# A change to a kernel

A Trainium2 kernel in Tile. Each change is traced through the code before it is run; then its result is given, and at the end why.

## The inputs

From the reference program:

~~~python
D_MODEL = 2048
BATCH = 1
SEQ = 256
DEPTH = 1
GRID_W = 64
CTX_LEN = 256
HEAD_DIM = 128
N_HEADS = D_MODEL // HEAD_DIM
N_KV_HEADS = N_HEADS // 4
WINDOW = 128
BLOCK = 128
C_CONV = D_MODEL
CONV_K = 31
FFN_HIDDEN = -(-8 * D_MODEL // (3 * 256)) * 256
ROPE_BASE = 10000.0
ALPHA = (2.0 * DEPTH) ** 0.25
BETA = (8.0 * DEPTH) ** -0.25
EPS = 1e-6
NEG_INF = -1e30
Q_COLS = N_HEADS * HEAD_DIM
KV_COLS = N_KV_HEADS * HEAD_DIM
OFF_K = Q_COLS
OFF_V = OFF_K + KV_COLS
OFF_GLU = OFF_V + KV_COLS
OFF_GATE = OFF_GLU + 2 * C_CONV
IN_COLS = OFF_GATE + 2 * D_MODEL
kernel_name = 'hybrid_gqa_conformer_dit_layer'
_first_inputs = setup_inputs
_narrow_inputs = setup_inputs
~~~

The reference program's inputs, by name, type and shape:

~~~text
x: float32 [1, 256, 2048]
c: float32 [1, 2048]
ctx: float32 [1, 256, 2048]
c_ctx: float32 [2048]
w_mod: float32 [1, 2048, 12288]
b_mod: float32 [1, 12288]
w_in: float32 [1, 2048, 11264]
attn_sink: float32 [1, 16]
conv_w: float32 [1, 31, 2048]
conv_b: float32 [1, 2048]
conv_norm_g: float32 [1, 2048]
conv_norm_b: float32 [1, 2048]
w_attn_proj: float32 [1, 2048, 2048]
w_conv_proj: float32 [1, 2048, 2048]
w_out: float32 [1, 2048, 2048]
ln1_g: float32 [1, 2048]
ln1_b: float32 [1, 2048]
w_ffn_in: float32 [1, 2048, 11264]
w_ffn_out: float32 [1, 5632, 2048]
ln2_g: float32 [1, 2048]
ln2_b: float32 [1, 2048]
~~~

## The kernel

This version passes the check below. Parts that the changes do not touch are left out, as marked.

~~~python
from contextlib import ExitStack
import numpy as np
import concourse.bass as bass
import concourse.tile as tile
from concourse import mybir
from concourse._compat import with_exitstack
F32 = mybir.dt.float32
F32R = mybir.dt.float32r
AF = mybir.ActivationFunctionType
OP = mybir.AluOpType
AX = mybir.AxisListType
ET = mybir.EngineType
PSUM = bass.MemoryType.PSUM
P = 128
SEQ = 256
D = 2048
KT = D // P
H = 16
HKV = 4
G = H // HKV
DH = 128
NK = 512
FF = 5632
NF = FF // P
TAPS = 31
PAD = TAPS // 2
GRID_W = 64
ALPHA = 2.0 ** 0.25
EPS = 1e-6
NEG = -1e30
SCALE = DH ** -0.5
OFF_K = H * DH
OFF_V = OFF_K + HKV * DH
OFF_A = OFF_V + HKV * DH
# ... lines 35 to 45 stand in the diff
    c = np.zeros((P, 1028), np.float32)
    c[:, 0:128] = np.eye(P, dtype=np.float32)
    t = np.arange(SEQ)
    n = DH // 4
    inv = (np.float32(10000.0) ** (-np.arange(n, dtype=np.float32) / np.float32(n))).astype(np.float32)
    pos = np.stack([t // GRID_W, t % GRID_W], 1).astype(np.float32)
    ang = pos[:, :, None] * inv
# ... lines 53 to 68 left out
def layer(ctx, tc, x, c, cx, c_ctx, w_mod, b_mod, w_in, attn_sink, conv_w, conv_b, conv_norm_g, conv_norm_b,
          w_attn_proj, w_conv_proj, w_out, ln1_g, ln1_b, w_ffn_in, w_ffn_out, ln2_g, ln2_b, consts, out):
    nc = tc.nc
    pe, act, dve, sp = nc.tensor, nc.scalar, nc.vector, nc.sync
    cp = ctx.enter_context(tc.tile_pool(name="cp", bufs=1))
    sb = ctx.enter_context(tc.tile_pool(name="sb", bufs=1))
    pp = ctx.enter_context(tc.tile_pool(name="pp", bufs=1, space=PSUM))
    ctx.enter_context(tc.manual_schedule(engines={ET.PE, ET.SP}))
    def t16(shape, name, dt=F32):
        return sb.tile(shape, dt, name=name, tag="t16", bufs=7)
    def t8(shape, name, dt=F32):
        return sb.tile(shape, dt, name=name, tag="t8", bufs=2)
    def sg(name, shape=(P, 512), dt=F32):
        return sb.tile(list(shape), dt, name=name, tag="sg", bufs=6)
    def small(n, name):
        return sb.tile([P, n], F32, name=name, tag="small" + name, bufs=2)
    def mm(name):
        return pp.tile([P, 512], F32, name=name, tag="mm", bufs=4)
    def aux(name):
        return pp.tile([P, 512], F32, name=name, tag="aux", bufs=2)
    def big(name):
        return pp.tile([P, 2, 512], F32, name=name, tag="big", bufs=1)
    flip = [0, True]
    def copy(o, i):
        flip[0] ^= 1
        if flip[0] or not flip[1]:
            act.activation(o, i, AF.Copy)
        else:
            dve.tensor_copy(o, i)
    def hi_lo(hi, lo, src):
        act.activation(hi, src, AF.Copy)
        dve.tensor_sub(lo, src, hi.bitcast(F32))
    cst = cp.tile([P, 1028], F32, name="cst")
    ident = cst[:, 0:128]
    ones = cst[:, 896:1024]
    sel = cst[:, 1024:1026]
# ... lines 105 to 125 left out
    vT = cp.tile([P, 112], F32, name="vT")
    cwT = cp.tile([P, 496], F32, name="cwT")
    csil = cp.tile([P, KT, 32], F32, name="csil")
    ones_d = cp.tile([P, P], F32, name="ones_d")
    shv = cp.tile([P, KT, 2], F32, name="shv")
    scv = cp.tile([P, KT, 2], F32, name="scv")
    mvx = cp.tile([P, 2, 2], F32, name="mvx")
    rsx = cp.tile([P, 2], F32, name="rsx")
    mvc = cp.tile([P, 2, 2], F32, name="mvc")
    rsc = cp.tile([P, 2], F32, name="rsc")
    mod2 = cp.tile([P, 2, KT], F32, name="mod2")
    AB = cp.tile([P, 2, KT], F32, name="AB")
    conv_bT, cn_gT, cn_bT, ln1_gT, ln1_bT = (vT[:, 32 + 16 * i:48 + 16 * i] for i in range(5))
    def rstd(r, var, tmp):
        dve.tensor_scalar(tmp[0], var, EPS, None, op0=OP.add)
# ... lines 141 to 145 left out
    def row_stats(xt, mv, r, name):
        st = sb.tile([P, 2, 4, 6], F32, name="st" + name, tag="st", bufs=2)
        for t in range(2):
            for q in range(4):
                dve.bn_stats(st[:, t, q, :], xt[:, t, 512 * q:512 * (q + 1)])
            dve.bn_aggr(mv[:, t, :], st[:, t])
        tm = small(4, "rs")
        rstd(r, mv[:, :, 1], (tm[:, 0:2], tm[:, 2:4]))
    units = []
    done = {}
    class Unit:
        pass
    def unit(kind, src, work, post=None, shape=(P, 4, 512)):
        u = Unit()
        u.kind, u.src, u.work, u.post, u.shape = kind, src, work, post, list(shape)
        u.after, u.keep = [], False
        units.append(u)
        return u
# ... lines 164 to 173 stand in the diff
            return
        nk, nc_ = u.shape[1:]
        h = max(1, nk // 2)
        u.hi, u.lo = [], []
        if u.keep:
            t = t16([P, 2, nk, nc_], f"hl{i}", F32R)
        for a in range(0, nk, h):
            if u.keep:
                hi, lo = t[:, 0, a:a + h], t[:, 1, a:a + h]
            else:
                hi = sb.tile([P, h, nc_], F32R, name=f"hi{i}_{a}", tag="whi", bufs=2 * SPLITS)
                lo = sb.tile([P, h, nc_], F32R, name=f"lo{i}_{a}", tag="wlo", bufs=2 * SPLITS)
            with tc.high_priority(offset=URGENT):
# ... lines 187 to 206 stand in the diff
            cs = slice(P * ct, P * ct + P)
            o = ps[ct // 2][:, 256 * (ct % 2):256 * (ct % 2) + 256]
            if True:
                k = k0 + ki
                l = last and ki == 3
                pe.matmul(o, u.hi[ki][:, cs], xh[:, k, :], start=first and ki == 0 and ct % 2 == 0, stop=False,
# ... lines 213 to 219 stand in the diff
            def work(u, q=q):
                if q == 0:
                    st["ps"] = [mm(f"{name}{i}") for i in range(2)]
                if not late:
                    mul(st["ps"], x2[0], x2[1], 4 * q, u, q == 0, q == 3)
                    return
                held.append(u)
                mul([st["ps"][0]], x2[0], x2[1], 4 * q, u, q == 0, q == 3, (0,))
                if q == 3:
# ... lines 229 to 239 stand in the diff
        def __getitem__(self, i):
            return self.v[i]
    hT, hcT, aT, yT, mT, h2T = (Lazy() for _ in range(6))
    env = {}
    def load_x(src, name):
        xt = t16([P, 2, D], name)
        for t in range(2):
            sp.dma_start(xt[:, t, :], src[P * t:P * t + P, :])
        env[name] = xt
    def norm_x(name, mv, r):
        xt = env[name]
        row_stats(xt, mv, r, name)
        for t in range(2):
            dve.tensor_scalar(xt[:, t, :], xt[:, t, :], mv[:, t, 0:1], r[:, t:t + 1], op0=OP.subtract, op1=OP.mult)
        xT = t16([P, KT, SEQ], name + "T")
        for k2 in range(KT // 2):
            ps = mm(f"{name}t{k2}").rearrange("p (k s) -> p k s", k=2)
            for i in range(2):
                for t in range(2):
                    k = 2 * k2 + i
                    pe.transpose(ps[:, i, P * t:P * t + P], xt[:, t, P * k:P * k + P], ident)
            copy(xT[:, 2 * k2:2 * k2 + 2, :], ps)
        env[name + "T"] = xT
    def vectors():
        ps = aux("cps")
        pe.transpose(ps[:, 0:32], cc, ident[0:32, 0:32])
        dve.memset(csil, 0.0)
        act.activation(csil[:, :, 0:2], ps[:, 0:32].rearrange("p (s k) -> p k s", s=2), AF.Silu)
    def vectors2():
        ps = mm("vps")
        pe.transpose(ps[:, 0:112], v1[0:112], ident[0:112, 0:112])
        dve.tensor_copy(vT, ps[:, 0:112])
        ps = mm("vps2")
        for i in range(4):
            n = 128 if i < 3 else 112
            pe.transpose(ps[:, P * i:P * i + n], v2[0:n, i, :], ident[0:n, 0:n])
# ... lines 276 to 327 stand in the diff
        cb = rope_c[:, t, :].unsqueeze(1).to_broadcast([P, G, DH])
        dve.tensor_tensor(dv, v, cb, OP.mult)
        t2 = sg("rope")
        pv = ps.rearrange("p (h a f e) -> p h a f e", h=G, a=2, f=2)
        tv = t2.rearrange("p (h a f e) -> p h a f e", h=G, a=2, f=2)
        sv = rope_s[:, t, :].rearrange("p (a f e) -> p a f e", a=2, f=2)
        for f in range(2):
            sbk = sv[:, :, f, :].unsqueeze(1).to_broadcast([P, G, 2, 32])
            dve.tensor_tensor(tv[:, :, :, f, :], pv[:, :, :, 1 - f, :], sbk, OP.mult)
        dve.tensor_add(dst, dst, t2)
    pieces = []
# ... lines 339 to 384 stand in the diff
            for t in range(2):
                ps = aux(f"kt{s}{t}").rearrange("p (h k) -> p h k", h=HKV)
                for h in range(HKV):
                    pe.transpose(ps[:, h, :], src[:, t, DH * h:DH * h + DH], ident)
                copy(env["kT"][:, :, 256 * s + P * t:256 * s + P * t + P], ps)
    def q_post(j, ps):
        if j == 0:
            s1, s2 = t16([P, 4096], "scr1"), t8([P, 2048], "scr2")
            env["p"] = s1[:, 0:2048].rearrange("p (h k) -> p h k", h=G)
            env["pT"] = s1[:, 2048:4096].rearrange("p (k q) -> p k q", k=4)
            env["qT"] = s2[:, 0:1024].rearrange("p (h s) -> p h s", h=G)
            env["qr"] = s2[:, 1024:2048].rearrange("p (t f) -> p t f", t=2)
            env["at"] = t16([P, H, SEQ], "at")
        for t in range(2):
            rope(env["qr"][:, t, :], ps[t], t)
    def q_transpose():
        for h2 in range(2):
            ps = aux("qt").rearrange("p (h s) -> p h s", h=2)
# ... lines 403 to 407 left out
    def scores(j, b, h2):
        ps = big(f"s{j}{b}{h2}")
# ... lines 410 to 412 left out
        ks = slice(P * (1 - b), P * (1 - b) + P)
# ... lines 414 to 433 left out
    def p_values(j, b):
        ps = aux("pv")
# ... lines 436 to 438 left out
        hs, qs = slice(G * j, G * j + G), slice(P * b, P * b + P)
        copy(env["at"][:, hs, qs], pv)
    def split_attn():
        aT.v = [t16([P, H, SEQ], "ahi", F32R), t16([P, H, SEQ], "alo", F32R)]
        for q in range(4):
            ks = slice(4 * q, 4 * q + 4)
            hi_lo(aT[0][:, ks, :], aT[1][:, ks, :], env["at"][:, ks, :])
    def mod_row(name, c0):
        n = [0]
        def work(u, k):
            if k == 0:
                acc = t8([P, D], name)
                env[name] = acc
# ... lines 452 to 459 stand in the diff
        return make
    def mod_bcast(name):
        acc = dst = env[name]
        for j in range(4):
            ps = aux(name + f"b{j}")
            js = slice(512 * j, 512 * j + 512)
            pe.matmul(ps, ones, acc[:, js], start=True, stop=True)
            act.activation(dst[:, js], ps, AF.Copy)
    def mod_cols(name, dst):
        acc = env[name]
        ps = aux(name + "c")
        for k in range(KT):
            pe.matmul(ps[:, k:k + 1], acc[:, P * k:P * k + P], ones[:, 0:1], start=k == 0, stop=k == KT - 1,
                      skip_group_check=True)
        dve.tensor_copy(dst, ps[:, 0:KT])
    conv_q = []
    def gt_post(j, ps):
        env[f"sg{j}"] = []
        for i in range(2):
            s = sg(f"gt{j}{i}")
            act.activation(s, ps[i], AF.Sigmoid)
            env[f"sg{j}"].append(s)
    def a_post(j, ps):
        if j == 0:
            env["y"] = t16([P, KT, SEQ], "y")
            ub = t16([P, 4096], "ub")
            env["u"] = [ub[:, 1144 * r:1144 * r + 1144].rearrange("p (k s) -> p k s", k=4) for r in range(3)]
            for r in range(3):
                dve.memset(env["u"][r][:, :, 0:PAD], 0.0)
                dve.memset(env["u"][r][:, :, PAD + SEQ:PAD + SEQ + PAD], 0.0)
        u = env["u"][j % 3]
# ... lines 491 to 512 stand in the diff
        for n in (4, 2, 1):
            dve.tensor_add(t[:, 0:n, :], t[:, 0:n, :], t[:, n:2 * n, :])
        env[name] = t
    def col_mean(name):
        ps = aux(name)[:, 0:SEQ]
        pe.matmul(ps, ones_d, env[name][:, 0, :], start=True, stop=True)
        return ps
    def conv_mean():
        y = env["y"]
        m = sg("cm", (P, SEQ))
        dve.tensor_copy(m, col_mean("ysum"))
        env["sq"] = t16([P, KT, SEQ], "sq")
        for q in range(4):
            ys = y[:, 4 * q:4 * q + 4, :]
            dve.tensor_tensor(ys, ys, m.unsqueeze(1).to_broadcast([P, 4, SEQ]), OP.subtract)
            act.activation(env["sq"][:, 4 * q:4 * q + 4, :], ys, AF.Square)
        col_sum(env["sq"], "sqsum")
    def conv_var():
# ... lines 531 to 534 left out
        yT.v = [t16([P, KT, SEQ], "yhi", F32R), t16([P, KT, SEQ], "ylo", F32R)]
        for q in range(4):
            ks = slice(4 * q, 4 * q + 4)
# ... lines 538 to 541 left out
    def ap_post(j, ps):
        if j == 0:
            env["m1"] = t16([P, KT, SEQ], "m1")
        for i in range(2):
            ks = slice(4 * j + 2 * i, 4 * j + 2 * i + 2)
            dve.tensor_tensor(env["m1"][:, ks, :].rearrange("p k s -> p (k s)"), ps[i], env[f"sga{j}"][i], OP.mult)
    def gc_post(j, ps):
        if j == 0:
            env["gc"] = t16([P, KT, SEQ], "gc")
        for i in range(2):
            ks = slice(4 * j + 2 * i, 4 * j + 2 * i + 2)
            act.activation(env["gc"][:, ks, :].rearrange("p k s -> p (k s)"), ps[i], AF.Sigmoid)
    def cp_post(j, ps):
        if j == 0:
            mT.v = [t16([P, KT, SEQ], "mhi", F32R), t16([P, KT, SEQ], "mlo", F32R)]
        for i in range(2):
            ks = slice(4 * j + 2 * i, 4 * j + 2 * i + 2)
            g = env["gc"][:, ks, :].rearrange("p k s -> p (k s)")
            m = env["m1"][:, ks, :].rearrange("p k s -> p (k s)")
            dve.tensor_tensor(g, ps[i], g, OP.mult)
            dve.tensor_add(m, m, g)
            hi_lo(mT[0][:, ks, :], mT[1][:, ks, :], env["m1"][:, ks, :])
    def reload_x():
        load_x(x, "z")
    def renorm_x():
        z = env["z"]
        for t in range(2):
            dve.tensor_scalar(z[:, t, :], z[:, t, :], mvx[:, t, 0:1], rsx[:, t:t + 1], op0=OP.subtract, op1=OP.mult)
    def residual(z, js, ps, g, t, st, q):
        tmp = sg(f"res{t}")
        dve.tensor_tensor(tmp, ps, g[:, js], OP.mult)
        dve.scalar_tensor_tensor(z[:, t, js], z[:, t, js], ALPHA, tmp, OP.mult, OP.add)
        dve.bn_stats(st[:, t, q, :], z[:, t, js])
    def wo_post(j, ps, t=None):
# ... lines 576 to 585 stand in the diff
        rstd(r, mv[:, 1:2], (tm[:, 0:1], tm[:, 1:2]))
        return mv, r
    def ln1(t):
        z = env["z"]
# ... lines 590 to 621 stand in the diff
        dve.tensor_add(AB[:, 1, :], AB[:, 1, :], mod2[:, 0, :])
    def bcast_rows(a, b, name):
        t = t16([P, 2, D], name)
        for i, s in enumerate((a, b)):
            act.dma_start(t[:, i, :], bass.AP(tensor=s.tensor, offset=s.offset, ap=[[0, P], [1, D]]))
        env[name] = t
    def x_new(t):
        z, l = env["z"], env["ln1"]
        dve.tensor_tensor(z[:, t, :], z[:, t, :], l[:, 0, :], OP.mult)
        dve.tensor_tensor(z[:, t, :], z[:, t, :], l[:, 1, :], OP.add)
    def hidden(k):
        return env["hid"][k // KT][:, k % KT, :]
    def fg_post(j, ps):
        if j == 0:
            env["hid"] = [t16([P, KT, SEQ], f"hid{i}") for i in range(3)]
        env[f"sgf{j}"] = []
        for i in range(2):
            s = sg(f"fg{j}{i}")
            act.activation(s, ps[i], AF.Silu)
            env[f"sgf{j}"].append(s)
    def fu_post(j, ps):
        for i in range(2):
            k = 4 * j + 2 * i
            o = env["hid"][k // KT][:, k % KT:k % KT + 2, :].rearrange("p k s -> p (k s)")
            dve.tensor_tensor(o, ps[i], env[f"sgf{j}"][i], OP.mult)
    def ffn_out_unit(hf, q):
        nq = NF // 2
        first, last, late = q == 0, q == nq - 1, hf == 1 and q >= nq - LATE
        k = 2 * q
        def work(u):
            if first:
                if hf == 0:
                    env["fo0"] = [[mm(f"fo0{t}{j}") for j in range(2)] for t in range(2)]
                else:
                    b = big("fo1")
                    env["fo1"] = [[b[:, 0, :], b[:, 1, :]], [aux("fo10"), aux("fo11")]]
            fo = env[f"fo{hf}"]
            if late:
                if q == nq - LATE:
                    env["hr"] = t16([P, 2, 2 * LATE, SEQ], "hrl", F32R)
                    env["held"] = []
                i = 2 * (q - nq + LATE)
                hr = [env["hr"][:, s, i:i + 2, :] for s in range(2)]
            else:
# ... lines 666 to 679 stand in the diff
        return u
    def fo_res(hf, t, j):
        if "st2" not in env:
            env["st2"] = sb.tile([P, 2, 4, 6], F32, name="st2", tag="st", bufs=2)
        jj = 2 * hf + j
# ... lines 685 to 692 stand in the diff
            dve.scalar_tensor_tensor(z[:, t, hs], z[:, t, hs], mv[:, 0:1], l[:, 0, hs], OP.subtract, OP.mult)
            dve.scalar_tensor_tensor(z[:, t, hs], z[:, t, hs], r, l[:, 1, hs], OP.mult, OP.add)
            sp.dma_start(out[P * t:P * t + P, hs], z[:, t, hs])
    rows_make = {n: mod_row(n, D * i) for n, i in (("g1", 2), ("sh2", 3), ("sc2", 4), ("g2", 5))}
    rows_left = [(n, k) for n in ("g1", "sh2", "sc2", "g2") for k in range(KT)]
    due = [0, 0, None]
    def sc2_done():
        mod_cols("sc2", mod2[:, 1, :])
# ... lines 701 to 708 stand in the diff
                units[-1].after.append(rows_done[due[2]])
            return
        if due[0] >= 100 and rows_left:
            due[0] -= 100
            n, k = rows_left.pop(0)
            rows_make[n](k)
            if k == KT - 1:
                due[1], due[2] = ROW_GAP, n
    def call(f):
# ... lines 718 to 777 stand in the diff
    glu[0].after.append(kv_finish)
    seq = qs + glu[24:] + pairs
    todo = [[] for _ in range(32)]
    for j in range(4):
        for b in range(2):
            e = 4 * j + 2 * b + 5
            todo[e + 4].append((0, p_values, (j, b)))
            for h2 in range(2):
                todo[e + h2].append((2, scores, (j, b, h2)))
                todo[e + h2 + 2].append((1, p_transpose, (h2,)))
        todo[4 * j + 4].append((3, q_transpose, ()))
    for u, t in zip(seq, todo):
# ... lines 790 to 801 stand in the diff
    ffn[16].after.append(lambda: x_new(0))
    ffn[18].after.append(lambda: x_new(1))
# ... lines 804 to 814 stand in the diff
            split += 1
        u.work(u)
        if u.post:
            u.post()
        for f in u.after:
            f()
_INS = ['x', 'c', 'ctx', 'c_ctx', 'w_mod', 'b_mod', 'w_in', 'attn_sink', 'conv_w', 'conv_b', 'conv_norm_g',
        'conv_norm_b', 'w_attn_proj', 'w_conv_proj', 'w_out', 'ln1_g', 'ln1_b', 'w_ffn_in', 'w_ffn_out', 'ln2_g',
        'ln2_b']
_OUT = (SEQ, D)
def kernel(**inputs):
# ... lines 826 to 829 left out
    for name in _INS:
# ... lines 831 to 833 left out
        args.append(nc.dram_tensor(f"in_{name}_dram", a.shape, F32, kind="ExternalInput").ap())
    arrays["consts_dram"] = constants()
    args.append(nc.dram_tensor("consts_dram", arrays["consts_dram"].shape, F32, kind="ExternalInput").ap())
    args.append(nc.dram_tensor("out_0_dram", _OUT, F32, kind="ExternalOutput").ap())
# ... lines 838 to 841 left out
~~~

## The check

Each version is built for the chip and then run in the instruction-level simulator with its race detector on. The run must end, and the outputs must be finite and agree with the reference within bounds. A version can fail by a data race, a semaphore race, a deadlock, NaN or inf, wrong values, a read of memory that it has not written, or a refusal by the build. The simulator fills memory that was never written with NaN and refuses most reads of bytes that still belong to an earlier tile. Tile gives a tile its slot at its first write; tiles of one tag take their slots in the order in which the code first writes them, while other ready work may be reordered; a deadlock over slots is found when the kernel is built. The race detector takes semaphore waits and drains, with what follows from them, as order. Queue order serves between TensorE's matmuls and transposes, except in the row-tile case below; on another engine it does not order a compute instruction's write after an earlier compute instruction's read, whatever the distance. It also counts as data races, when nothing orders them, two engines on one PSUM bank and 32-partition quadrant, reads included; two matmuls from different row tiles of one tiling mode into one bank and quadrant; and two Pool instructions in which different Q7 cores both read or both write the same 16 partitions, the cores being counted from each operand's start partition. A wait on an engine's compute instruction covers its earlier compute instructions. Most reads of SBUF or PSUM bytes last written under another tensor's name are refused, padding included.

## Change 1, to the kernel above

~~~diff
--- before.py
+++ after.py
@@ -35,11 +35,11 @@
 OFF_GT = OFF_A + D
 OFF_GA = OFF_GT + D
 OFF_GC = OFF_GA + D
-LOADS = 3
+LOADS = 4
+RAWS = 3
 SPLITS = 2
 URGENT = 2000
-BACK = 300
-GROUPS = (2, 2, 4, 4, 2, 2)
+CONV_RATE = 155
 LATE = 3
 ROW_GAP = 3
 def constants():
@@ -164,10 +164,10 @@
     def wsrc(w, k0, c0, nk=4, ncol=512):
         return w[k0 * P:(k0 + nk) * P, c0:c0 + ncol].rearrange("(k p) n -> p k n", p=P)
     def emit_load(u, i):
-        if u.kind == "call":
+        if u.kind in ("call", "f"):
             u.src()
             return
-        u.raw = sb.tile(u.shape, F32, name=f"raw{i}", tag="raw", bufs=LOADS)
+        u.raw = sb.tile(u.shape, F32, name=f"raw{i}", tag="raw", bufs=RAWS)
         sp.dma_start(u.raw, u.src)
     def emit_split(u, i):
         if u.kind != "w":
@@ -187,20 +187,18 @@
                 hi_lo(hi, lo, u.raw[:, a:a + h])
             u.hi += [hi[:, k] for k in range(h)]
             u.lo += [lo[:, k] for k in range(h)]
-    def mm_as(ps, xh, xl, k0, u, first, last, toks=(0, 1), nk=4, nj=1):
+    def mm_as(ps, xh, xl, k0, u, first, last, toks=(0, 1), nk=4, cols=None):
         for ki in range(nk):
             for i, t in enumerate(toks):
                 ts = slice(P * t, P * t + P)
                 a, b = xh[:, k0 + ki, ts], xl[:, k0 + ki, ts]
                 f, l = first and ki == 0, last and ki == nk - 1
-                for j in range(nj):
-                    js = slice(512 * j, 512 * j + 512)
-                    o = ps[i][j] if nj > 1 else ps[i]
+                outs = [(ps[i], slice(0, 512))] if cols is None else \
+                    [(ps[i][n], slice(512 * j, 512 * j + 512)) for n, j in enumerate(cols)]
+                for o, js in outs:
                     pe.matmul(o, a, u.hi[ki][:, js], start=f, stop=False, skip_group_check=True)
                     pe.matmul(o, a, u.lo[ki][:, js], start=False, stop=False, skip_group_check=True)
-                for j in range(nj):
-                    js = slice(512 * j, 512 * j + 512)
-                    o = ps[i][j] if nj > 1 else ps[i]
+                for o, js in outs:
                     pe.matmul(o, b, u.hi[ki][:, js], start=False, stop=l, skip_group_check=True)
     def mm_ws(ps, xh, xl, k0, u, first, last):
         for ct, ki in [(ct, ki) for a in (0, 2) for ct in range(4) for ki in (a, a + 1)]:
@@ -213,7 +211,7 @@
                           skip_group_check=True)
                 pe.matmul(o, u.hi[ki][:, cs], xl[:, k, :], start=False, stop=False, skip_group_check=True)
                 pe.matmul(o, u.lo[ki][:, cs], xh[:, k, :], start=False, stop=l, skip_group_check=True)
-    def chunk(lst, mul, w, c0, x2, post, name, num=0, den=1, late=False):
+    def chunk(lst, mul, w, c0, x2, post, name, rate=0, late=False):
         st = {}
         held = []
         for q in range(4):
@@ -229,11 +227,13 @@
                     post(st["ps"], 0)
                     for i, v in enumerate(held):
                         mul([st["ps"][1]], x2[0], x2[1], 4 * i, v, i == 0, i == 3, (1,))
+                        if i >= 2:
+                            ln1_rest(0, (2 * i - 4, 2 * i - 3))
                     post(st["ps"], 1)
             u = unit("w", wsrc(w, 4 * q, c0), work, (lambda: post(st["ps"])) if q == 3 and not late else None)
             u.keep = late and q < 2
             lst.append(u)
-            add_rows(num, den)
+            add_rows(rate)
     class Lazy:
         def __init__(self):
             self.v = [None, None]
@@ -276,52 +276,58 @@
         dve.tensor_copy(cwT, ps[:, 0:496])
         dve.tensor_scalar(nsink, sink, -1.0, None, op0=OP.mult)
         dve.tensor_scalar(ones_d, ones, 1.0 / D, None, op0=OP.mult)
-    def mod_head(k0, n, kind):
+    def mod_head(k0, kind):
         st = {}
         c0 = (0, D)[kind] + P * k0
-        nk = 16 // n
-        nu = KT // nk
+        def load(q):
+            if q == 0:
+                st["w"] = t16([P, KT, 2 * P], f"wm{k0}{kind}")
+            sp.dma_start(st["w"][:, 8 * q:8 * q + 8, :], wsrc(w_mod, 8 * q, c0, 8, 2 * P))
         def evac():
-            st["a"] = sg(f"moda{k0}{kind}", (P, n * P))
-            act.activation(st["a"], st["ps"][:, 0:n * P], AF.Copy)
+            st["a"] = sg(f"moda{k0}{kind}", (P, 2 * P))
+            act.activation(st["a"], st["ps"][:, 0:2 * P], AF.Copy)
         def reduce():
             ps = aux(f"modr{k0}{kind}")
-            for i in range(n):
-                pe.matmul(ps[:, 2 * i:2 * i + 2], st["a"][:, P * i:P * i + P], sel, start=i == 0, stop=i == n - 1,
+            for i in range(2):
+                pe.matmul(ps[:, 2 * i:2 * i + 2], st["a"][:, P * i:P * i + P], sel, start=i == 0, stop=i == 1,
                           skip_group_check=True)
-            ks = slice(k0, k0 + n)
-            bm = vT[:, 16 * kind + k0:16 * kind + k0 + n].unsqueeze(2).to_broadcast([P, n, 2])
-            r = ps[:, 0:2 * n].rearrange("p (k s) -> p k s", s=2)
+            ks = slice(k0, k0 + 2)
+            bm = vT[:, 16 * kind + k0:16 * kind + k0 + 2].unsqueeze(2).to_broadcast([P, 2, 2])
+            r = ps[:, 0:4].rearrange("p (k s) -> p k s", s=2)
             if kind == 0:
                 dve.tensor_tensor(shv[:, ks, :], r, bm, OP.add)
             else:
                 dve.scalar_tensor_tensor(scv[:, ks, :], r, 1.0, bm, OP.add, OP.add)
         us = []
-        for q in range(nu):
+        for q in range(2):
             def work(u, q=q):
                 if q == 0:
                     st["ps"] = aux(f"mod{k0}{kind}")
-                for i in range(nk):
+                for i in range(8):
                     j = i % 4
-                    pe.matmul(st["ps"][32 * j:32 * j + 32, 0:n * P], csil[:, nk * q + i, :], u.raw[:, i, :],
-                              start=q == 0 and i < 4, stop=q == nu - 1 and i >= nk - 4, skip_group_check=True,
+                    pe.matmul(st["ps"][32 * j:32 * j + 32, 0:2 * P], csil[:, 8 * q + i, :], st["w"][:, 8 * q + i, :],
+                              start=q == 0 and i < 4, stop=q == 1 and i >= 4, skip_group_check=True,
                               tile_position=(0, 32 * j))
-            us.append(unit("f", wsrc(w_mod, nk * q, c0, nk, n * P), work, evac if q == nu - 1 else None,
-                           shape=(P, nk, n * P)))
+            us.append(unit("f", lambda q=q: load(q), work, evac if q == 1 else None))
         return us, reduce
-    def modulate(k0, n):
-        for s, (src, dst) in enumerate((("x", hT), ("ctx", hcT))):
-            if k0 == 0:
-                dst.v = [t16([P, KT, SEQ], f"h{s}hi", F32R), t16([P, KT, SEQ], f"h{s}lo", F32R)]
+    def modulate(k0):
+        if k0 == 0:
+            hT.v = [t16([P, KT, SEQ], f"hhi", F32R), t16([P, KT, SEQ], f"hlo", F32R)]
+        ks = slice(k0, k0 + 2)
+        for s, src in enumerate(("x", "ctx")):
+            if s == 0:
+                hi, lo = hT[0][:, ks, :], hT[1][:, ks, :]
+            else:
+                if k0 == 0:
+                    env["hc"] = t8([P, 2, 2, 2, SEQ], "hc", F32R)
+                hi, lo = (env["hc"][:, k0 // 2 % 2, i] for i in range(2))
             xT = env[src + "T"]
-            for k2 in range(k0, k0 + n, 2):
-                tmp = sg(f"hm{s}{k2}", (P, 2, SEQ))
-                for i in range(2):
-                    k = k2 + i
-                    dve.tensor_scalar(tmp[:, i, :], xT[:, k, :], scv[:, k, s:s + 1], shv[:, k, s:s + 1],
-                                      op0=OP.mult, op1=OP.add)
-                ks = slice(k2, k2 + 2)
-                hi_lo(dst[0][:, ks, :], dst[1][:, ks, :], tmp)
+            tmp = sg(f"hm{s}{k0}", (P, 2, SEQ))
+            for i in range(2):
+                k = k0 + i
+                dve.tensor_scalar(tmp[:, i, :], xT[:, k, :], scv[:, k, s:s + 1], shv[:, k, s:s + 1],
+                                  op0=OP.mult, op1=OP.add)
+            hi_lo(hi, lo, tmp)
     def rope(dst, ps, t):
         v = ps.rearrange("p (h d) -> p h d", h=G)
         dv = dst.rearrange("p (h d) -> p h d", h=G)
@@ -339,46 +345,50 @@
     def run_pieces(n):
         for _ in range(min(n, len(pieces))):
             pieces.pop(0)()
-    def kv_unit(k0, n, kind):
-        st = {}
-        def piece(u, i, s):
-            k = k0 + i
-            if s == 0:
-                if k == 0:
-                    env[f"kv{kind}"] = [mm(f"kv{kind}{t}") for t in range(2)]
-                ps, x2, f, l = env[f"kv{kind}"], hT, k == 0, k == KT - 1
+    def kv_piece(u, k0, i, kind, s):
+        k = k0 + i
+        if s == 0:
+            if k == 0:
+                env[f"kv{kind}"] = [mm(f"kv{kind}{t}") for t in range(2)]
+            ps, f, l = env[f"kv{kind}"], k == 0, k == KT - 1
+            hi, lo = hT[0][:, k, :], hT[1][:, k, :]
+        else:
+            if i == 0:
+                b = env["kvb"] = big(f"kvc{k0}{kind}")
+            b = env["kvb"]
+            ps, f, l = [b[:, 0, :], b[:, 1, :]], i == 0, i == 1
+            hi, lo = (env["hc"][:, k0 // 2 % 2, z, i, :] for z in range(2))
+        cs = slice(512 * kind, 512 * kind + 512)
+        for t in range(2):
+            ts = slice(P * t, P * t + P)
+            pe.matmul(ps[t], hi[:, ts], u.hi[i][:, cs], start=f, stop=False, skip_group_check=True)
+            pe.matmul(ps[t], hi[:, ts], u.lo[i][:, cs], start=False, stop=False, skip_group_check=True)
+            pe.matmul(ps[t], lo[:, ts], u.hi[i][:, cs], start=False, stop=l, skip_group_check=True)
+        if s == 1 and i == 1:
+            if k0 == 0 and kind == 0:
+                env["kx"] = t8([P, 2, 2, 512], "kx")
+                kv = t16([P, 4096], "kvt")
+                env["kT"] = kv[:, 0:2048].rearrange("p (h k) -> p h k", h=HKV)
+                env["v"] = kv[:, 2048:4096].rearrange("p (k f) -> p k f", k=4)
+            dst = env["kx"][:, 1] if kind == 0 else env["v"][:, 2:4, :]
+            if k0 == 0:
+                copy(dst, b)
             else:
-                if i == 0:
-                    st["b"] = big(f"kvc{k0}{kind}")
-                ps, x2, f, l = [st["b"][:, 0, :], st["b"][:, 1, :]], hcT, i == 0, i == n - 1
-            for t in range(2):
-                ts = slice(P * t, P * t + P)
-                pe.matmul(ps[t], x2[0][:, k, ts], u.hi[i][:, :], start=f, stop=False, skip_group_check=True)
-                pe.matmul(ps[t], x2[0][:, k, ts], u.lo[i][:, :], start=False, stop=False, skip_group_check=True)
-                pe.matmul(ps[t], x2[1][:, k, ts], u.hi[i][:, :], start=False, stop=l, skip_group_check=True)
-            if s == 1 and i == n - 1:
-                if k0 == 0 and kind == 0:
-                    env["kc"] = t8([P, 2, 512], "kc")
-                    kv = t16([P, 4096], "kvt")
-                    env["kT"] = kv[:, 0:2048].rearrange("p (h k) -> p h k", h=HKV)
-                    env["v"] = kv[:, 2048:4096].rearrange("p (k f) -> p k f", k=4)
-                dst = env["kc"] if kind == 0 else env["v"][:, 2:4, :]
-                if k0 == 0:
-                    copy(dst, st["b"])
-                else:
-                    dve.tensor_add(dst, st["b"], dst)
+                dve.tensor_add(dst, b, dst)
+    def kv_unit(k0):
+        order = ((0, 0), (1, 0), (0, 1), (1, 1)) if k0 == 0 else ((0, 0), (0, 1), (1, 0), (1, 1))
         def work(u):
-            for s in range(2):
-                for i in range(n):
-                    pieces.append(lambda i=i, s=s: piece(u, i, s))
-        return unit("w", wsrc(w_in, k0, (OFF_K, OFF_V)[kind], n), work, shape=(P, n, 512))
+            for kind, s in order:
+                for i in range(2):
+                    pieces.append(lambda kind=kind, s=s, i=i: kv_piece(u, k0, i, kind, s))
+        return unit("w", wsrc(w_in, k0, OFF_K, 2, 1024), work, shape=(P, 2, 1024))
     def kv_rope():
-        kr = t8([P, 2, 512], "kr")
+        kr = env["kr"] = env["kx"][:, 0]
+        env["kc"] = env["kx"][:, 1]
         for t in range(2):
             act.activation(env["v"][:, t, :], env["kv1"][t], AF.Copy)
         for t in range(2):
             rope(kr[:, t, :], env["kv0"][t], t)
-        env["kr"] = kr
     def kv_finish():
         flip[1] = False
         for s, src in enumerate((env["kr"], env["kc"])):
@@ -452,8 +462,7 @@
                 dve.memset(acc, 0.0)
                 act.dma_start(acc[0:1, :], b_mod[:, c0:c0 + D])
             acc = env[name]
-            with tc.high_priority(offset=-BACK):
-                dve.scalar_tensor_tensor(acc, u.raw.rearrange("p a b -> p (a b)"), csil[:, k, 0:1], acc, OP.mult, OP.add)
+            dve.scalar_tensor_tensor(acc, u.raw.rearrange("p a b -> p (a b)"), csil[:, k, 0:1], acc, OP.mult, OP.add)
         def make(k):
             return unit("m", w_mod[k * P:(k + 1) * P, c0:c0 + D].rearrange("p (a b) -> p a b", a=4),
                         lambda u: work(u, k))
@@ -491,22 +500,31 @@
         for i in range(2):
             dve.tensor_tensor(u[:, 2 * i:2 * i + 2, PAD:PAD + SEQ], ps[i].rearrange("p (k s) -> p k s", k=2),
                               env[f"sg{j}"][i].rearrange("p (k s) -> p k s", k=2), OP.mult)
-        y = env["y"]
         for tap in range(TAPS):
+            conv_q.append((j, tap))
+    def conv_group(j, tap, on_act):
+        y, u, k0 = env["y"], env["u"][j % 3], 4 * j
+        ws = [cwT[:, KT * tap + k0 + ct:KT * tap + k0 + ct + 1] for ct in range(4)]
+        if on_act and tap:
+            b = big(f"cv{j}{tap}").rearrange("p a (b s) -> p (a b) s", b=2)
             for ct in range(4):
-                def op(tap=tap, ct=ct):
-                    k = 4 * j + ct
-                    src = u[:, ct, tap:tap + SEQ]
-                    w = cwT[:, KT * tap + k:KT * tap + k + 1]
-                    if tap == 0:
-                        dve.tensor_scalar(y[:, k, :], src, w, conv_bT[:, k:k + 1], op0=OP.mult, op1=OP.add)
-                    else:
-                        dve.scalar_tensor_tensor(y[:, k, :], src, w, y[:, k, :], OP.mult, OP.add)
-                conv_q.append(op)
-    def conv_step(n):
-        for _ in range(min(n, len(conv_q))):
-            with tc.high_priority(offset=-BACK):
-                conv_q.pop(0)()
+                act.activation(b[:, ct, :], u[:, ct, tap:tap + SEQ], AF.Copy, scale=ws[ct])
+            dve.tensor_add(y[:, k0:k0 + 4, :], b, y[:, k0:k0 + 4, :])
+            return
+        for ct in range(4):
+            k = k0 + ct
+            src = u[:, ct, tap:tap + SEQ]
+            if tap == 0:
+                dve.tensor_scalar(y[:, k, :], src, ws[ct], conv_bT[:, k:k + 1], op0=OP.mult, op1=OP.add)
+            else:
+                dve.scalar_tensor_tensor(y[:, k, :], src, ws[ct], y[:, k, :], OP.mult, OP.add)
+    conv_n = [0, 0]
+    def conv_step(n, on_act=False):
+        conv_n[0] += n
+        while conv_n[0] >= 100 and conv_q:
+            conv_n[0] -= 100
+            conv_n[1] ^= 1
+            conv_group(*conv_q.pop(0), on_act and conv_n[1])
     def col_sum(src, name):
         t = t16([P, 8, SEQ], name)
         dve.tensor_add(t, src[:, 0:8, :], src[:, 8:16, :])
@@ -576,10 +594,13 @@
         if j == 0:
             env["st1"] = sb.tile([P, 2, 4, 6], F32, name="st1", tag="st", bufs=2)
         js = slice(512 * j, 512 * j + 512)
-        for i in range(2) if t is None else (t,):
-            residual(env["z"], js, ps[i], env["g1"], i, env["st1"], j)
-        if t is not None:
-            ln1(t)
+        if t is None:
+            for i in range(2):
+                residual(env["z"], js, ps[i], env["g1"], i, env["st1"], j)
+        else:
+            with tc.high_priority(offset=URGENT):
+                residual(env["z"], js, ps[t], env["g1"], t, env["st1"], j)
+                ln1(t)
     def aggr(st, t):
         mv, r, tm = small(2, "mv"), small(1, "r"), small(2, "rs1")
         dve.bn_aggr(mv, st[:, t])
@@ -590,32 +611,29 @@
         mv, r = aggr(env["st1"], t)
         if t == 0:
             h2T.v = [t16([P, KT, SEQ], "h2hi", F32R), t16([P, KT, SEQ], "h2lo", F32R)]
-        ts = slice(P * t, P * t + P)
         for q in range(4):
             hs = slice(512 * q, 512 * q + 512)
             dve.tensor_scalar(z[:, t, hs], z[:, t, hs], mv[:, 0:1], r, op0=OP.subtract, op1=OP.mult)
-        def rest():
-            for q in range(4):
-                ps = aux(f"n{t}{q}").rearrange("p (k s) -> p k s", k=4)
-                tmp = sg(f"h2_{t}{q}", (P, 4, P))
-                for i in range(4):
-                    k = 4 * q + i
-                    pe.transpose(ps[:, i, :], z[:, t, P * k:P * k + P], ident)
-                for i in range(4):
-                    k = 4 * q + i
-                    if i % 2 == 0:
-                        dve.tensor_scalar(tmp[:, i, :], ps[:, i, :], AB[:, 0, k:k + 1], AB[:, 1, k:k + 1],
-                                          op0=OP.mult, op1=OP.add)
-                    else:
-                        act.activation(tmp[:, i, :], ps[:, i, :], AF.Identity, scale=AB[:, 0, k:k + 1],
-                                       bias=AB[:, 1, k:k + 1])
-                ks = slice(4 * q, 4 * q + 4)
-                hi_lo(h2T[0][:, ks, ts], h2T[1][:, ks, ts], tmp)
-        if t == 0:
-            env["ln1_rest"] = rest
-        else:
-            env["ln1_rest"]()
-            rest()
+        if t == 1:
+            ln1_rest(1, range(4))
+    def ln1_rest(t, qs_):
+        z, ts = env["z"], slice(P * t, P * t + P)
+        for q in qs_:
+            ps = aux(f"n{t}{q}").rearrange("p (k s) -> p k s", k=4)
+            tmp = sg(f"h2_{t}{q}", (P, 4, P))
+            for i in range(4):
+                k = 4 * q + i
+                pe.transpose(ps[:, i, :], z[:, t, P * k:P * k + P], ident)
+            for i in range(4):
+                k = 4 * q + i
+                if q % 2 == 0:
+                    dve.tensor_scalar(tmp[:, i, :], ps[:, i, :], AB[:, 0, k:k + 1], AB[:, 1, k:k + 1],
+                                      op0=OP.mult, op1=OP.add)
+                else:
+                    act.activation(tmp[:, i, :], ps[:, i, :], AF.Identity, scale=AB[:, 0, k:k + 1],
+                                   bias=AB[:, 1, k:k + 1])
+            ks = slice(4 * q, 4 * q + 4)
+            hi_lo(h2T[0][:, ks, ts], h2T[1][:, ks, ts], tmp)
     def ab():
         dve.scalar_tensor_tensor(AB[:, 0, :], mod2[:, 1, :], 1.0, ln1_gT, OP.add, OP.mult)
         dve.scalar_tensor_tensor(AB[:, 1, :], mod2[:, 1, :], 1.0, ln1_bT, OP.add, OP.mult)
@@ -666,14 +684,18 @@
                 hr = [sg(f"hr{hf}{q}{i}", (P, 2, SEQ), F32R) for i in range(2)]
             hi_lo(hr[0], hr[1], env["hid"][k // KT][:, k % KT:k % KT + 2, :])
             if not late:
-                mm_as(fo, hr[0], hr[1], 0, u, first, last, nk=2, nj=2)
+                mm_as(fo, hr[0], hr[1], 0, u, first, last, nk=2, cols=(0, 1))
                 return
             env["held"].append((u, hr))
-            mm_as(fo[:1], hr[0], hr[1], 0, u, first, last, (0,), nk=2, nj=2)
+            mm_as(fo[:1], hr[0], hr[1], 0, u, first, last, (0,), nk=2, cols=(0, 1))
             if last:
+                for j in range(2):
+                    fo_res(1, 0, j)
                 ln2(0)
-                for v, h in env["held"]:
-                    mm_as(fo[1:], h[0], h[1], 0, v, False, v is u, (1,), nk=2, nj=2)
+                for j in range(2):
+                    for v, h in env["held"]:
+                        mm_as([[fo[1][j]]], h[0], h[1], 0, v, False, v is u, (1,), nk=2, cols=(j,))
+                    fo_res(1, 1, j)
                 ln2(1)
         u = unit("w", wsrc(w_ffn_out, k, 1024 * hf, 2, 1024), work, shape=(P, 2, 1024))
         u.keep = late and q < nq - 2
@@ -685,8 +707,6 @@
         residual(env["z"], slice(512 * jj, 512 * jj + 512), env[f"fo{hf}"][t][j], env["g2"], t, env["st2"], jj)
     def ln2(t):
         z, l = env["z"], env["ln2"]
-        for j in range(2):
-            fo_res(1, t, j)
         mv, r = aggr(env["st2"], t)
         for q in range(4):
             hs = slice(512 * q, 512 * q + 512)
@@ -701,8 +721,8 @@
         ab()
     rows_done = {"g1": lambda: mod_bcast("g1"), "sh2": lambda: mod_cols("sh2", mod2[:, 0, :]), "sc2": sc2_done,
                  "g2": lambda: mod_bcast("g2")}
-    def add_rows(num, den):
-        due[0] += num
+    def add_rows(rate):
+        due[0] += rate
         if due[1]:
             due[1] -= 1
             if due[1] == 0:
@@ -718,60 +738,54 @@
         return unit("call", lambda: None, lambda u: f())
     call(vectors)
     unit("call", lambda: load_x(x, "x"), lambda u: None)
-    k0 = 0
-    for gi, n in enumerate(GROUPS):
-        us0, red0 = mod_head(k0, n, 0)
+    for gi in range(KT // 2):
+        us, red0 = mod_head(2 * gi, 0)
         if gi == 0:
             call(vectors2)
             call(lambda: norm_x("x", mvx, rsx))
-            unit("call", lambda: load_x(cx, "ctx"), lambda u: None)
-        us1, red1 = mod_head(k0, n, 1)
-        if gi == 0:
-            call(lambda: norm_x("ctx", mvc, rsc))
-        np_ = 4 * GROUPS[gi - 1] - 4 if gi else 0
-        us = us0 + us1
+        us1, red1 = mod_head(2 * gi, 1)
+        us = us + us1
         for i, u in enumerate(us):
-            cnt = np_ * (i + 1) // len(us) - np_ * i // len(us)
-            u.after.append(lambda cnt=cnt: run_pieces(cnt))
+            u.after.append(lambda i=i: run_pieces((2, 2, 1, 1)[i]))
         us1[0].after.append(red0)
-        def end(k0=k0, n=n, red1=red1):
+        def end(gi=gi, red1=red1):
             run_pieces(1)
             red1()
             run_pieces(100)
-            modulate(k0, n)
+            modulate(2 * gi)
+        if gi == 0:
+            unit("call", lambda: load_x(cx, "ctx"), lambda u: norm_x("ctx", mvc, rsc))
         call(end)
-        kv_unit(k0, n, 0)
-        kv_unit(k0, n, 1)
-        k0 += n
+        kv_unit(2 * gi)
     call(lambda: run_pieces(100))
     call(kv_rope)
     glu, qs, pairs, gcu, cpu, wou, ffn, fo = ([] for _ in range(8))
     def glu_chunk(j):
-        chunk(glu, mm_ws, w_in, OFF_GT + 512 * j, hT, lambda ps: gt_post(j, ps), f"gt{j}", 35, 100)
-        chunk(glu, mm_ws, w_in, OFF_A + 512 * j, hT, lambda ps: a_post(j, ps), f"a{j}", 35, 100)
+        chunk(glu, mm_ws, w_in, OFF_GT + 512 * j, hT, lambda ps: gt_post(j, ps), f"gt{j}", 30)
+        chunk(glu, mm_ws, w_in, OFF_A + 512 * j, hT, lambda ps: a_post(j, ps), f"a{j}", 30)
     for j in range(3):
         glu_chunk(j)
     for j in range(4):
-        chunk(qs, mm_as, w_in, 512 * j, hT, lambda ps, j=j: q_post(j, ps), f"q{j}", 35, 100)
+        chunk(qs, mm_as, w_in, 512 * j, hT, lambda ps, j=j: q_post(j, ps), f"q{j}", 30)
     glu_chunk(3)
     def ga(j):
-        chunk(pairs, mm_ws, w_in, OFF_GA + 512 * j, hT, lambda ps: gt_post(f"a{j}", ps), f"ga{j}", 35, 100)
+        chunk(pairs, mm_ws, w_in, OFF_GA + 512 * j, hT, lambda ps: gt_post(f"a{j}", ps), f"ga{j}", 30)
     def ap(j):
-        chunk(pairs, mm_ws, w_attn_proj, 512 * j, aT, lambda ps: ap_post(j, ps), f"ap{j}", 35, 100)
+        chunk(pairs, mm_ws, w_attn_proj, 512 * j, aT, lambda ps: ap_post(j, ps), f"ap{j}", 30)
     for f, j in ((ga, 0), (ap, 0), (ga, 1), (ap, 1), (ga, 2), (ap, 2), (ga, 3), (ap, 3)):
         f(j)
     for j in range(4):
-        chunk(gcu, mm_ws, w_in, OFF_GC + 512 * j, hT, lambda ps, j=j: gc_post(j, ps), f"gc{j}", 35, 100)
+        chunk(gcu, mm_ws, w_in, OFF_GC + 512 * j, hT, lambda ps, j=j: gc_post(j, ps), f"gc{j}", 50)
     for j in range(4):
-        chunk(cpu, mm_ws, w_conv_proj, 512 * j, yT, lambda ps, j=j: cp_post(j, ps), f"cp{j}", 45, 100)
+        chunk(cpu, mm_ws, w_conv_proj, 512 * j, yT, lambda ps, j=j: cp_post(j, ps), f"cp{j}", 60)
     unit("call", lambda: load_x(x, "z"), lambda u: renorm_x())
     for j in range(4):
-        chunk(wou, mm_as, w_out, 512 * j, mT, lambda ps, t=None, j=j: wo_post(j, ps, t), f"wo{j}", 60 if j < 3 else 0, 100,
+        chunk(wou, mm_as, w_out, 512 * j, mT, lambda ps, t=None, j=j: wo_post(j, ps, t), f"wo{j}", 60 if j < 3 else 0,
               late=j == 3)
     assert rows_left[0] == ("g2", 0) and due[1] == 0, (rows_left[0], due)
     for j in range(11):
-        chunk(ffn, mm_ws, w_ffn_in, 512 * j, h2T, lambda ps, j=j: fg_post(j, ps), f"fg{j}", 25, 100)
-        chunk(ffn, mm_ws, w_ffn_in, FF + 512 * j, h2T, lambda ps, j=j: fu_post(j, ps), f"fu{j}", 25, 100)
+        chunk(ffn, mm_ws, w_ffn_in, 512 * j, h2T, lambda ps, j=j: fg_post(j, ps), f"fg{j}", 25 if j else 0)
+        chunk(ffn, mm_ws, w_ffn_in, FF + 512 * j, h2T, lambda ps, j=j: fu_post(j, ps), f"fu{j}", 25 if j else 0)
     for hf in range(2):
         for q in range(NF // 2):
             fo.append(ffn_out_unit(hf, q))
@@ -790,12 +804,12 @@
         for _, f, a in sorted(t, key=lambda x: x[0]):
             u.after.append(lambda f=f, a=a: f(*a))
     seq[23].after.append(split_attn)
-    conv_slots = (glu[:24] + qs + glu[24:] + pairs)[8:]
-    per = -(-4 * 4 * TAPS // len(conv_slots))
-    for u in conv_slots:
-        u.after.append(lambda: conv_step(per))
-    gcu[0].after.append(lambda: conv_step(1000))
-    gcu[1].after.append(lambda: col_sum(env["y"], "ysum"))
+    conv_slots = [(u, True) for u in glu[8:24]] + [(u, False) for u in qs + glu[24:]] + \
+        [(u, True) for u in pairs + gcu[:1]]
+    for u, a in conv_slots:
+        u.after.append(lambda a=a: conv_step(CONV_RATE, a))
+    gcu[1].after.append(lambda: conv_step(100000))
+    gcu[2].after.append(lambda: col_sum(env["y"], "ysum"))
     gcu[4].after.append(conv_mean)
     gcu[8].after.append(conv_var)
     ffn[8].after.append(lambda: bcast_rows(ln1_g, ln1_b, "ln1"))
@@ -804,11 +818,13 @@
     fo[1].after.append(lambda: bcast_rows(ln2_g, ln2_b, "ln2"))
     for i in range(4):
         fo[NF // 2 + 1 + 2 * i].after.append(lambda i=i: fo_res(0, i // 2, i % 2))
-    loaded = split = 0
+    loaded = split = ahead = 0
     for i, u in enumerate(units):
-        while loaded < len(units) and loaded < i + 1 + LOADS:
+        while loaded < len(units) and (loaded <= i or ahead < LOADS):
             emit_load(units[loaded], loaded)
+            ahead += units[loaded].kind != "call"
             loaded += 1
+        ahead -= u.kind != "call"
         split = max(split, i)
         while split < len(units) and split < min(loaded, i + SPLITS):
             emit_split(units[split], split)
~~~

### Trace

1. Hunks in order.
- Constants: `LOADS` 4, `RAWS` 3, `CONV_RATE` 155.
- `emit_load`: kind "f" loads itself; tag `raw` keeps 3 slots.
- `mm_as`: `cols` replaces `nj`.
- `chunk`: `rate`; `ln1_rest(0, …)` inside the held loop (`aux`, `sg`, h2T).
- `mod_head`: weights in a `t16` tile [P,16,256]. `modulate`: context halves in `t8` tile `hc`.
- `kv_piece`/`kv_unit`: 1024-column unit; `big`, `mm`, `t8` tile `kx`. `kv_rope` uses `kx`.
- `mod_row`: priority dropped.
- `conv_group`: ScalarE writes `big`, VectorE adds it into `y`.
- `wo_post`, `ln1_rest`: priority, engine chosen per q.
- FFN tail: `fo_res` moved out of `ln2`.
- Unit list, rates, conv slots, load loop.

2. Load loop. Units: 0 vectors, 1 x, 2-3 wm00, 4 vectors2, 5 norm x, 6-7 wm01, 8 ctx, 9 end, 10 kv0, 11-14 wm20/wm21, 15 end, 16 kv2. Loads: i=0 units 0-7; i=3 units 8-10; i=4 unit 11; i=7 unit 12; i=8 unit 13; i=11 unit 14; i=12 units 15-16; i=13 unit 17; i=15 unit 19; i=19 unit 23. `loaded <= i` makes each unit loaded before its work.

3. Do 7 `t16` slots (wm is 16·256·4 = 16 KiB) suffice? First writes: x, wm00, wm01, ctx, wm20, xT, wm21, ctxT, hhi, hlo. At ctxT, wm00 (unit 3), x (unit 5) and wm01 (unit 7) are free: 5 live. After hhi and hlo: wm20, wm21, xT, ctxT, hhi, hlo = 6. At unit 15: wm40, wm41, xT, ctxT, hhi, hlo, kvt = 7, wm21 having ended at unit 14. At i=19 wm60 needs the slot of wm40, whose last matmul is in unit 18, and everything that matmul needs was loaded earlier on SP. The count touches 7 and never 8. The tags of cc, v1 and v2 are in lines left out.

4. Tag `raw`: at trip i units i..i+3 are loaded into 3 slots. A "w" unit i was split at trip i-1, so its slot frees. For an "m" unit i the reader is the VectorE `scalar_tensor_tensor`, needing only raw i, `csil` and `acc` (whose DMA is on `act`), so the waiting SP load forms no cycle. Tags `whi`/`wlo` (4 slots): a kv unit has nk=2, h=1, two tiles; the next kv unit is split at the `end` trip and takes the other two.

5. `mod_head`: i=0..3 at q=0 start the four quadrants `32*j`, columns 0:256, and `evac` reads exactly those columns on 128 partitions. Rows are `8*q+i` in both `csil` and `st["w"]`. `red0` reads `vT`, written in unit 4, and runs after unit 6. At most two `aux` tiles are live (mod kind 1, modr kind 0).

6. Pieces: 8 per group, run 2+2+1+1, then 1, then the rest, all before `modulate(2*gi)`. `hc[:, k0//2%2]` is written by `modulate(k0)` before `kv_unit(k0)` queues its readers, with index [buf, z, i] on both sides. `kv0`/`kv1` take all 4 `mm` slots from unit 11; the last `norm_x` is unit 8. `big` (1 slot): each kind allocates at i=0 and frees on the copy or add at i=1 before the other kind allocates. k0=0 copies into `kx[:, 1]` and `v[:, 2:4]`, later groups add, with one PSUM input. `cs` 0:512 is K and 512:1024 is V, since OFF_V = OFF_K+512. `kx[:, 0]` is written by `rope` before `kv_finish` reads it.

7. scr2 lives from qs[3] to seq[20] (call 45); sh2 starts at call 58.

8. The assert. Calls 1-80 at 30, 81-96 at 50, 97-112 at 60, 113-124 at 60, 125-128 at 0. Row 16 comes at call 54 (1620), gap 55-57. Row 24 at call 80, row 32 at call 96 (3200), gap 97-99, caught up by call 102 (row 35, 3560). Row 41 at call 112 (4160), row 48 at call 123 (4820), gap 124-126, remainder 80 < 100. So `rows_left[0] == ("g2", 0)` and `due[1] == 0`. `sc2_done` hangs on wou[13], so `AB` is written before `ln1_rest` in wou[15]. For g2: 80+25n ≥ 1600 at n=61 of 80, broadcast at n=64, before any `fo_res`.

9. Convolution. Is `u[0]` overwritten by `a_post(3)` too early? 39 slots precede it: 6045/100 = 60 groups ≥ 31, so j=0 is fully emitted. 73 slots give 113 of 124 groups; `conv_step(100000)` at gcu[1] drains 11 on VectorE, and `col_sum` follows at gcu[2]. Tap 0 always takes the VectorE branch (`on_act and tap`), so `y` is written before any add.

10. The ScalarE path. The view gives four 256-column pieces over two banks, all written before `tensor_add` reads `b`. The Trainium skill, "PSUM — Partial Sum Buffer", allows ScalarE 4-byte writes and one PSUM input per VectorE instruction; both hold. It also warns that two engines on one bank and quadrant collide: the add is a read-after-write on the same tile, and the next writer waits for the single slot's release. The Trainium skill, "ScalarE: Activation LUTs", gives scale as an immediate or a [128,1] pointer, which is what `ws[ct]` is, in fp32. `scores` uses `big` at seq 5..20, where slots have `on_act` False; ScalarE use resumes at seq 25. The start flags of `scores` are in lines left out.

11. Late wo chunk. `post(ps, 0)` normalises z[:,0]; i=2 runs q=0,1 and i=3 runs q=2,3, covering 0..3; `ln1(1)` runs all four for t=1. h2hi and h2lo are now first written after i=2: z, mhi, mlo, h2hi, h2lo, and at most both hl tiles = 7. The split of ffn[0] waits for the two tiles of held[2], whose matmuls stand on PE before the new transposes, so no cycle. One engine now reads each `aux` bank.

12. FFN tail. `[[fo[1][j]]]` with `cols=(j,)` gives `ps[0][0]` and columns 512j; the group began at q=0, and stop comes at `v is u`. Every held unit is read twice; one is kept in `t16`, two sit in the four `whi` slots, and no unit follows. `fo_res(1,t,0..1)` precede `ln2(t)`, and `fo_res(0,…)` ran at fo[23..29], so all of `st2` is written before `aggr`. PE writes fo11 while VectorE reads fo10, separate tiles.

13. Weighing. No step ends in a fault, and no tag grows. The tightest points are the exact 7 of `t16` in the head, closed by wm40 ending at unit 18, and the ScalarE writes into `big`, closed by `bufs=1` and by `dve.tensor_add(y[:, k0:k0 + 4, :], b, …)` reading only what the four activations wrote. The version is expected to pass; a slot deadlock or a build refusal is the remaining risk.

Verdict before the run: it passes the check (chance of passing: 75 in 100).

### Result

The version passed the check.

## Why change 1 passed

A near version deadlocked:

~~~text
DeadlockException: Deadlock detected!
Tile xt4_206 (needed by I-207, InstMatmult from kernel.py::259) is waiting for a slot of tag 'mm' of pool 'pp' (bufs=4); all of that tag's slots are held by xt0_182, xt1_188, xt2_194, xt3_200.
Tile xT_181 (needed by I-187, InstActivation from kernel.py::94) is waiting for a slot of tag 't16' of pool 'sb' (bufs=7); all of that tag's slots are held by ctx_106, wm01_103, wm20_111, wm21_114, wm40_119, wm41_122, x_97.
Tile hi22_0_565 (needed by I-567, InstActivation from kernel.py::98) is waiting for a slot of tag 'whi' of pool 'sb' (bufs=4); all of that tag's slots are held by hi10_0_322, hi10_1_326, hi16_0_441, hi16_1_445.
[cut]
~~~

From that version to this one:

~~~diff
--- before.py
+++ after.py
@@ -36,5 +36,6 @@
 OFF_GA = OFF_GT + D
 OFF_GC = OFF_GA + D
-LOADS = 3
+LOADS = 4
+RAWS = 3
 SPLITS = 2
 URGENT = 2000
@@ -164,8 +165,8 @@
         return w[k0 * P:(k0 + nk) * P, c0:c0 + ncol].rearrange("(k p) n -> p k n", p=P)
     def emit_load(u, i):
-        if u.kind == "call":
+        if u.kind in ("call", "f"):
             u.src()
             return
-        u.raw = sb.tile(u.shape, F32, name=f"raw{i}", tag="raw", bufs=LOADS)
+        u.raw = sb.tile(u.shape, F32, name=f"raw{i}", tag="raw", bufs=RAWS)
         sp.dma_start(u.raw, u.src)
     def emit_split(u, i):
@@ -308,5 +309,5 @@
                               start=q == 0 and i < 4, stop=q == 1 and i >= 4, skip_group_check=True,
                               tile_position=(0, 32 * j))
-            us.append(unit("call", lambda q=q: load(q), work, evac if q == 1 else None))
+            us.append(unit("f", lambda q=q: load(q), work, evac if q == 1 else None))
         return us, reduce
     def modulate(k0):
~~~

The fragile place is tag `t16` (`bufs=7`) in the head, where `load(q)` now puts each wm tile. The check's description says tiles of one tag are first written in code order. The run-ahead of the loads therefore decides who holds a slot when `xT` needs one.

The protection is in the code: `unit("f", lambda q=q: load(q), …)` together with `ahead += units[loaded].kind != "call"`. Each half-load counts against `LOADS = 4`. Trip 0 stops after unit 7. At `xT` five tiles are live: x, wm01, ctx, wm20 and xT.

In the near version these units were "call" and went uncounted. With `LOADS = 3`, trip 0 ran to the third counted unit (10, 16, 22). That put eight tiles ahead of `xT`: x, wm00, wm01, ctx, wm20, wm21, wm40, wm41. Once wm00 freed, the other seven held every slot, exactly the holders named in the message.

`xT_181` got no slot, so the copies out of xt0 to xt3 could not run. `xt4_206` then got no `mm` slot, and x was never released. The wm01 matmuls likely sat behind that transpose under `manual_schedule`. The `whi` line is likely a consequence of this stall.

The pass is a simulator result; the chip was not run.

The trace in hindsight. Steps 2 and 3 decided it. The load trips recount correctly with "f" units counted. The `t16` peak is 7 at unit 15. The trace did not count at `xT`, where the near version broke; the count there is 5.

Step 6 is slightly false: "take all 4 `mm` slots from unit 11". `kv0` takes two after unit 11 and `kv1` takes two after unit 12. The conclusion is unaffected.

Step 8 is also slightly false on row 41: it comes at call 111, where the sum is exactly 4100, not at call 112 (4160). Row 48 and the assert are unaffected. The other counts in steps 8 and 9 (4820, 80, 61, 39, 73, 113) hold.

Steps 3 (tags of cc, v1, v2) and 10 (start flags of `scores`) rested on left-out lines. The pass settles both, along with the deadlock and refusal doubts, for the build and simulator.

To carry over. When loads move into a shared pool tag and a look-ahead counter skips some unit kinds, run the load loop by hand from trip 0. Count that tag's live tiles at each first write against `bufs`, including the first compute tile that must free an earlier one.
